# A change to a kernel

A Trainium2 kernel in raw Bass. Each change is traced through the code before it is run; then its result is given, and at the end why.

## The inputs

From the reference program:

~~~python
D_MODEL = 1024
BATCH = 1
SEQ = 256
DEPTH = 2
A_HEAD_DIM = 64
A_HEADS = D_MODEL // A_HEAD_DIM
DILATED_PAIRS = ((128, 1), (512, 4), (2048, 16))
DBLK = 128
MLA_HEADS = D_MODEL // 64
Q_RANK = 3 * D_MODEL // 8
KV_RANK = D_MODEL // 4
NOPE_DIM = 64
ROPE_DIM = 32
QK_DIM = NOPE_DIM + ROPE_DIM
V_DIM = 64
QBLK = 128
ROPE_THETA = 10000.0
N_EXPERTS = 64
N_GROUPS = 8
TOPK_GROUPS = 4
TOP_K = 6
EXPERT_DIM = D_MODEL // 4
SHARED_DIM = D_MODEL // 4
ROUTED_SCALE = 2.5
EXPERT_BLOCK = 256
NORM_EPS = 1e-6
kernel_name = 'yoco_dilated_mla_moe_adaln_block'
_drawn_inputs = setup_inputs
def setup_inputs(seed: int = 0) -> dict:
    key = jax.random.key(seed)
    ks = jax.random.split(key, 40)
    ctr = [0]
    def nxt():
        ctr[0] += 1
        return ks[ctr[0] - 1]
    f32 = jnp.float32
    D = D_MODEL
    n_a, n_b = _layer_split()
    def w(shape, fan_in, scale=1.0):
        return jax.random.normal(nxt(), shape, f32) * (scale * fan_in ** -0.5)
    def gain(shape):
        return 1.0 + 0.05 * jax.random.normal(nxt(), shape, f32)
    def small(shape, s):
        return s * jax.random.normal(nxt(), shape, f32)
    x = jax.random.normal(nxt(), (BATCH, SEQ, D), f32)
    c = jax.random.normal(nxt(), (BATCH, D), f32)
    pos = (jnp.arange(SEQ, dtype=jnp.int32)[None, :]
           + jax.random.randint(nxt(), (BATCH, 1), 0, 64, dtype=jnp.int32))
    return {
        'x': x, 'c': c, 'pos': pos,
        'ada_w': w((DEPTH, D, 6 * D), D, 0.5),
        'ada_b': small((DEPTH, 6 * D), 0.05),
        'norm1_g': gain((DEPTH, D)),
        'norm2_g': gain((DEPTH, D)),
        'a_w_qkv': w((n_a, D, 3 * A_HEADS * A_HEAD_DIM), D),
        'a_q_norm': gain((n_a, A_HEAD_DIM)),
        'a_k_norm': gain((n_a, A_HEAD_DIM)),
        'a_w_o': w((n_a, A_HEADS * A_HEAD_DIM, D), A_HEADS * A_HEAD_DIM),
        'kv_ada_w': w((D, 2 * D), D, 0.5),
        'kv_ada_b': small((2 * D,), 0.05),
        'kv_norm_g': gain((D,)),
        'kv_w_down': w((D, KV_RANK + ROPE_DIM), D),
        'kv_latent_norm': gain((KV_RANK,)),
        'kv_w_uk': w((KV_RANK, MLA_HEADS * NOPE_DIM), KV_RANK),
        'kv_w_uv': w((KV_RANK, MLA_HEADS * V_DIM), KV_RANK),
        'kv_k_norm': gain((QK_DIM,)),
        'b_w_dq': w((n_b, D, Q_RANK), D),
        'b_q_latent_norm': gain((n_b, Q_RANK)),
        'b_w_uq': w((n_b, Q_RANK, MLA_HEADS * QK_DIM), Q_RANK),
        'b_q_norm': gain((n_b, QK_DIM)),
        'b_w_o': w((n_b, MLA_HEADS * V_DIM, D), MLA_HEADS * V_DIM),
        'moe_w_router': w((DEPTH, D, N_EXPERTS), D),
        'moe_router_bias': small((DEPTH, N_EXPERTS), 0.01),
        'moe_w_gate_up': w((DEPTH, N_EXPERTS, D, 2 * EXPERT_DIM), D),
        'moe_w_down': w((DEPTH, N_EXPERTS, EXPERT_DIM, D), EXPERT_DIM),
        'moe_shared_gate_up': w((DEPTH, D, 2 * SHARED_DIM), D),
        'moe_shared_down': w((DEPTH, SHARED_DIM, D), SHARED_DIM),
    }
def setup_inputs(seed=0):
    import zlib
    import numpy as np
    out = dict(_drawn_inputs(seed))
    spreads = {}
    factors = {'kv_norm_g': 4.284,
     'kv_latent_norm': 3.358,
     'kv_k_norm': 5.584,
     'b_q_latent_norm': 4.97,
     'b_q_norm': 7.57}
    for name, (base, spread) in spreads.items():
        noise = np.random.default_rng([zlib.crc32(name.encode()), seed]).standard_normal(out[name].shape)
        drawn = base * np.exp(spread * noise) if base else spread * noise
        out[name] = __import__('jax').numpy.asarray(drawn.astype(out[name].dtype))
    for name, factor in factors.items():
        out[name] = (out[name] * factor).astype(out[name].dtype)
    return out
~~~

## The kernel

This version passes the check below. Parts that the changes do not touch are left out, as marked.

~~~python
import itertools
from contextlib import ExitStack
import numpy as np
import concourse.bass as bass
from concourse import mybir
P = 128
F32 = mybir.dt.float32
F32R = mybir.dt.float32r
I32 = mybir.dt.int32
ALU = mybir.AluOpType
ACT = mybir.ActivationFunctionType
AX_X = mybir.AxisListType.X
N = 256
NT = N // P
D = 1024
KT = D // P
H = 16
HD = 64
# ... lines 19 to 42 left out
SC = 3 * P
# ... lines 44 to 54 left out
        for s0 in range(0, width, tile):
# ... lines 56 to 103 left out
def assign_units():
    turn_of = {turn: i for i, turn in enumerate(reading_order())}
    def turn_read(item):
        kind, j, half = item
# ... lines 108 to 115 left out
    for p in range(2, NP):
        loads.append([item for item in weight_items(p) if item not in unit] + ([SHARED] if p == SHARED_DOWN - 1 else []))
        for item in loads[-1]:
            i = min(range(len(free)), key=lambda i: free[i])
            _, u = free.pop(i)
# ... lines 121 to 131 left out
NCONST = _at
# ... lines 133 to 167 left out
def build(nc: bass.Bass, t: dict, out: bass.AP):
    with ExitStack() as ctx:
        sems = {}
        def sem(name):
            if name not in sems:
                sems[name] = ctx.enter_context(nc.semaphore(name))
            return sems[name]
        def sb(name, shape, dt=F32, scope=ctx):
            return scope.enter_context(nc.sbuf_tensor(name, shape, dt))
        bank = [ctx.enter_context(nc.psum_tensor(f"bank{i}", [P, 512], F32)) for i in range(8)]
        x = sb("x", [P, NT, D])
        xn = sb("xn", [P, NT, D])
        hT = sb("hT", [P, KT, N])
        gate_all = sb("gate", [P, 3, D])
        gate = gate_all[:, 1:3, :]
# ... lines 183 to 189 left out
        cst = sb("cst", [P, NCONST])
# ... lines 191 to 205 left out
        def col(name, i=0, n=1, rows=P):
            return vcol[0:rows, VR[name][0] + i:VR[name][0] + i + n]
        with ExitStack() as early:
            rows_a = sb("rows_a", [P, P], scope=early)
            rows_b = sb("rows_b", [P, P], scope=early)
        with ExitStack() as att:
            qT = sb("qT", [P, H, N], scope=att)
            kT = sb("kT", [P, H, N], scope=att)
            v_sb = sb("v_sb", [P, NT, D], scope=att)
# ... lines 215 to 229 left out
            with ExitStack() as heads:
                s_sb = sb("s_sb", [P, 4, SC], scope=heads)
                p_sb = sb("p_sb", [P, 4, SC], scope=heads)
                pT_sb = sb("pT_sb", [P, 4, SC], scope=heads)
# ... lines 234 to 255 left out
            hkvT = qT[:, 0:8, :]
# ... lines 257 to 298 left out
        junk = sb("junk", [P, D])
# ... lines 300 to 407 left out
        def slot(name):
            i = number[name]
            _, _, k, n = chunks[i]
# ... lines 411 to 438 left out
        def _(sp):
            def load_chunks(names):
                for name in names:
                    i = number[name]
                    _, src, k, n = chunks[i]
# ... lines 444 to 454 left out
            def gate_bias(l, g):
                c0 = (2 + 3 * g) * D
                sp.dma_start(gate[:, g, :], t["ada_b"][l:l + 1, c0:c0 + D].broadcast_to([P, D])).then_inc(sem("gate_in"), 16)
            def unit_load(l, item, e=None):
# ... lines 459 to 463 left out
                elif u == 12:
                    sp.wait_ge(sem("xT_ps"), 4 * (2 * l + 2))
# ... lines 466 to 471 left out
                if item == SHARED:
                    dst, src = down_of(l, item), by_rows(t["moe_shared_down"][l])
                elif kind == "gu":
                    dst, src = gu_half(l, j, half), gu_src[l](e)[:, half * KT // 2:(half + 1) * KT // 2, :]
                else:
                    dst, src = down_of(l, item), dn_src[l](e)
                sp.dma_start(dst, src).then_inc(sem(f"unit_in{u}"), 16)
# ... lines 479 to 494 left out
            for l in range(2):
                if l == 0:
# ... lines 497 to 504 left out
                    sp.wait_ge(sem("rows_zero"), 1)
                    for dst, src in ROWS_B:
                        sp.dma_start(dst, src).then_inc(sem("rows_b_in"), 16)
# ... lines 508 to 510 left out
                    sp.dma_start(cst[:, NCONST_A:NCONST], t["consts"][:, NCONST_A:NCONST]).then_inc(sem("mask_in"), 16)
# ... lines 512 to 526 left out
                    sp.wait_ge(sem("xT_ps"), 4)
# ... lines 528 to 541 left out
                    sp.dma_start(ropeg[:, 0, :], t["b_q_norm"][0:1, HD:QK].broadcast_to([P, ROPE])).then_inc(sem("router_in"), 16)
# ... lines 543 to 569 left out
                for items in LOADS:
# ... lines 571 to 577 left out
                    if items is LOADS[-1]:
# ... lines 579 to 612 left out
        def _(pe):
# ... lines 614 to 617 left out
            def used(name, ins):
                ins.then_inc(sem(f"chunk_used{ring_of(number[name])}"), 1)
            def mm(o, a, b, first, last):
# ... lines 621 to 627 stand in the diff
                    for kk in range(2):
                        for ti in range(NT):
                            k = 2 * j + kk
                            last = tr(bank[j][:, kk * N + ti * P:kk * N + (ti + 1) * P], xn[:, ti, k * P:(k + 1) * P])
                    last.then_inc(sem("xT_ps"), 1)
                if n == 3:
# ... lines 634 to 639 stand in the diff
                pe.wait_ge(sem("row_sb"), ADA_TURN[g] + 1)
                for m in range(4):
                    last = mm(bank[7][:, m:m + 13:4], row_of[g][:, m * P:(m + 1) * P], const("quarters"), True, True)
                last.then_inc(sem("ada_ps"), 1)
            def ada_sums(g):
                pe.wait_ge(sem("mod_sb"), ADA_TURN[g])
                pe.wait_ge(sem("gate_sb"), GATES_BY[g])
# ... lines 647 to 653 left out
                for q in range(4):
                    last = mm(bank[7][32 * q:32 * q + 1, :], const("ones")[:, 0:1], sums[:, q * 512:(q + 1) * 512], True, True)
                last.then_inc(sem("ada_sums"), 1)
            def ada_steps(g, k0, k1):
                if k0 == 0:
                    pe.wait_ge(sem("mod_sb"), ADA_TURN[g])
                    pe.wait_ge(sem("gate_sb"), GATES_BY[g])
                for k in range(k0, k1):
                    w = use(("ada", g, k))
                    for q in range(4):
                        last = mm(bank[7][32 * q:32 * q + 1, :], csilu[:, k:k + 1], w[:, 0, q * 512:(q + 1) * 512], k == 0,
                                  k == KT - 1)
                    used(("ada", g, k), last)
            def gate_half(n, half, b=7):
# ... lines 668 to 670 left out
                if n != 1 and b == 7:
                    pe.wait_ge(sem("gate_sb"), 2 * n + half)
                mm(bank[b][:, :], const("quarters")[:, q:q + 1].broadcast_to([P, P]), row_of[g][:, :], True, True)\
                    .then_inc(sem("gate_ps"), 1)
            def attention(l, q_of, k_of):
                heads, pairs = H * l, H // 2 * l
                def scores(g):
                    if g >= 2:
                        pe.wait_ge(sem("s_ready"), heads + 2 * g - 2)
                    for c0, c1, kn in ((0, P, P), (P, SC, N)):
                        for h in (2 * g, 2 * g + 1):
                            last = mm(bank[h % 4][:, c0:c1], q_of(h)[:, c0:c0 + P], k_of(h)[:, 0:kn], True, True)
                    last.then_inc(sem("s_ps"), 1)
                def p_transposes(h):
                    pe.wait_ge(sem("p_norm"), heads + h + 1)
                    if h >= 2:
                        pe.wait_ge(sem("pT_sb"), heads + h - 1)
                    for c in range(3):
                        last = tr(bank[4 + h % 2][:, c * P:(c + 1) * P], p_sb[:, h % 4, c * P:(c + 1) * P])
                    last.then_inc(sem("pT_ps"), 1)
                def values(g):
# ... lines 692 to 702 stand in the diff
                    for k in range(k0, k1):
                        pe.wait_ge(sem("o_sb"), pairs + k + 1)
                        for ti in range(NT):
                            last = nc.tensor.matmul(bank[WO_BANK[0]][:, ti * N:(ti + 1) * N], hT[:, k, ti * P:(ti + 1) * P], w[:, k, :],
                                                    start=k == 0 and ti == 0, stop=k == KT - 1, skip_group_check=True)
                    if k1 == KT:
                        used(("wo", l, 0), last)
                for g in range(H // 2 + 3):
                    if g < H // 2:
                        scores(g)
                        if l == 0 and g == 0:
                            ada_columns(2)
# ... lines 715 to 723 stand in the diff
                            for half in range(2):
                                mm(bank[6 + half][:, :], const("ones"), diag[:, 4 * half:4 * half + 4, :]
                                   .rearrange("p k n -> p (k n)"), True, True).then_inc(sem("gate_ps"), 1)
                    if g == 3:
                        pe.wait_ge(sem("gate_sb"), 2 * l + 4)
                    if g == H // 2:
# ... lines 730 to 732 left out
                    if g == H // 2 + 1:
                        first_output(4, 5)
                    if 2 <= g < H // 2 + 2:
# ... lines 736 to 739 left out
                    if g == H // 2 + 1:
                        first_output(5, 6)
                first_output(6, KT)
                for c in range(1, 4):
# ... lines 744 to 748 left out
                    for ti in range(NT):
                        for k in range(KT):
                            last = mm(bank[WO_BANK[c]][:, ti * N:(ti + 1) * N], hT[:, k, ti * P:(ti + 1) * P], w[:, k, :],
                                      k == 0, k == KT - 1)
                    if c < 3:
                        used(("wo", l, c), last)
# ... lines 755 to 766 stand in the diff
                            last = nc.tensor.matmul(bank[4][:, ti * E:(ti + 1) * E], hT[:, k, ti * P:(ti + 1) * P],
                                                    w_router[:, k, :], start=k == 0 and ti == 0, stop=k == KT - 1,
                                                    skip_group_check=True)
                last.then_inc(sem("logits"), 1)
                for j in range(4):
                    ti, half = j // 2, j % 2
                    for k in range(4):
                        last = tr(bank[j][:, k * P:(k + 1) * P], hT[:, 4 * half + k, ti * P:(ti + 1) * P])
                    last.then_inc(sem("h_ps"), 1)
                def shared_gate_up(j, f, b):
                    w = use(("sgu", l, j))
                    for k in range(KT):
                        last = mm(bank[b][:, f * N:(f + 1) * N], w[:, k, f * P:(f + 1) * P], hT[:, k, :], k == 0, k == KT - 1)
                    if f == FE // P - 1:
                        used(("sgu", l, j), last)
                pe.wait_ge(sem("gate_sb"), 6 * l + 2)
# ... lines 783 to 785 left out
                mm(bank[4][:, 0:E], const("tri"), chosen[:, 0, :], True, True)
                mm(bank[4][:, E:2 * E], const("ones"), chosen[:, 0, :], True, False)
                mm(bank[4][:, E:2 * E], const("tri"), chosen[:, 1, :], False, True).then_inc(sem("ranks"), 1)
                for ti in range(NT):
                    mm(bank[5][0:E, 0:E], const("ones")[:, 0:E], chosen[:, ti, :], ti == 0, ti == NT - 1)
                for ti in range(NT):
                    last = mm(bank[5][0:E, E:E + 1], chosen[:, ti, :], const("ones")[:, 0:1], ti == 0, ti == NT - 1)
                last.then_inc(sem("ranks"), 1)
                shared_gate_up(0, 1, 6)
                def gather_half(i, half, banks=(4, 7)):
                    pe.wait_ge(sem(f"sel_ready{l}"), i + 1)
                    for kk in range(4):
                        o = bank[banks[kk // 2]][:, (kk % 2) * N:(kk % 2 + 1) * N]
                        for ti in range(NT):
                            for h in (h_hi, h_lo):
                                last = mm(o, h[:, ti, 4 * half + kk, :], sel[:, ti, :], ti == 0 and h is h_hi,
                                          ti == NT - 1 and h is h_lo)
                    last.then_inc(sem(f"gath_done{l}"), 1)
                def gather_pair(p):
                    pe.wait_ge(sem(f"sel_ready{l}"), p - (NP - NP // 2 - 1))
                    for k in range(KT):
                        o = bank[4 if k < 4 else 7][:, (k % 4) * P:(k % 4 + 1) * P]
                        for ti in range(NT):
                            for h in (h_hi, h_lo):
                                last = mm(o, h[:, ti, k, :], sel[:, ti, 0:P], ti == 0 and h is h_hi, ti == NT - 1 and h is h_lo)
# ... lines 811 to 843 left out
                def weights_transposed(turn, at):
                    pe.wait_ge(sem(f"selw_ready{l}"), turn)
# ... lines 846 to 871 left out
                def shared_down():
                    pe.wait_ge(sem("sh_h"), l + 1)
                    pe.wait_ge(sem("shared_gated"), l + 1)
                    for ti in range(NT):
                        for half in range(2):
                            for f in range(2):
                                last = nc.tensor.matmul(bank[2 * ti + half][:, :], sh_h[:, f, ti * P:(ti + 1) * P],
                                                        down_of(l, SHARED)[:, f, half * 512:(half + 1) * 512], start=False, stop=False,
                                                        skip_group_check=True)
# ... lines 881 to 891 left out
                mm(bank[1][0:1, 0:E], const("row")[0:E, :], hot[:, :], True, True).then_inc(sem("tables_ps"), 1)
# ... lines 893 to 904 left out
                mm(bank[1][0:1, 132:133], flag[:, 3:4], const("ones")[0:E, 0:1], True, True).then_inc(sem("tables_ps"), 1)
# ... lines 906 to 926 left out
                mm(bank[5][0:1, 384:384 + OVER], const("row")[0:E, :], onehot[:, 4, :], True, True).then_inc(sem("tables_ps"), 1)
# ... lines 928 to 956 left out
                with pe.If(trips > NP):
                    with pe.Fori(NP, trips) as p:
# ... lines 959 to 963 left out
                        for k in range(KT):
                            for u in range(2):
                                last = mm(bank[5][u * C:(u + 1) * C, :], xg[l][0][:, k, u * C:(u + 1) * C],
# ... lines 967 to 971 left out
                        for half in range(2):
                            for f in range(2):
                                for u in range(2):
                                    last = mm(bank[6 + half][u * C:(u + 1) * C, :], hhT[:, f, u * C:(u + 1) * C],
# ... lines 976 to 978 left out
            def first_transposes(j):
                if j == 3:
                    pe.wait_ge(sem("hT_dve"), 1)
# ... lines 982 to 985 left out
                last.then_inc(sem("xT_ps"), 1)
            def block_sums(j):
# ... lines 988 to 990 left out
                for k in range(2):
                    for q in range(4):
                        last = nc.tensor.matmul(bank[7][32 * q:32 * q + 1, :], csilu[:, 2 * q + k:2 * q + k + 1],
                                                ada_0[j][:, 2 * q + k, :, :].rearrange("p s n -> p (s n)"), start=k == 0,
                                                stop=k == 1, skip_group_check=True)
                last.then_inc(sem("ada_0_used"), 1)
            def block_columns(j):
                pe.wait_ge(sem("row_sb"), j + 1)
                for m in range(4):
                    last = mm(bank[7][:, m:m + 1], ada_row[:, m * P:(m + 1) * P], const("strips"), True, True)
                last.then_inc(sem("ada_ps"), 1)
            def qkv_block(j, cs):
                pe.wait_ge(sem("hT_dve"), j + 1)
                pe.wait_ge(sem(f"qkv_in{j}"), 16)
                for c in cs:
                    for ti in range(NT):
                        for k in range(2):
                            last = nc.tensor.matmul(bank[c][:, ti * N:(ti + 1) * N], hT[:, 2 * j + k, ti * P:(ti + 1) * P],
                                                    qkv_rows[j][:, k, c * N:(c + 1) * N], start=j == 0 and ti == 0 and k == 0,
                                                    stop=j == 3 and k == 1, skip_group_check=True)
                    if j == 3:
# ... lines 1012 to 1027 stand in the diff
                    first_transposes(3)
                if j < 3:
                    block_sums(j + 1)
# ... lines 1031 to 1046 left out
            for c in range(4, 12):
# ... lines 1048 to 1052 left out
                for ti in range(NT):
                    for k in range(KT):
                        last = mm(bank[QKV_BANK[c % 5]][:, ti * N:(ti + 1) * N], hT[:, k, ti * P:(ti + 1) * P], w[:, k, :],
# ... lines 1056 to 1068 left out
            pair = lambda tt: (lambda h: tt[HD * (h % 2):HD * (h % 2) + HD, h // 2, :])
# ... lines 1070 to 1073 left out
            def down_to(name, b, n):
                w = use(name)
                src = hkvT if name[0] == "kvd" else hT
                for ti in range(NT):
                    for k in range(KT):
                        last = mm(bank[b][:, ti * n:(ti + 1) * n], src[:, k, ti * P:(ti + 1) * P], w[:, k, :],
                                  k == 0, k == KT - 1)
                used(name, last)
            def up_row(src, w, kn, n, ti, banks):
                for half, b in enumerate(banks):
                    for k in range(kn):
                        last = mm(bank[b][:, 0:n], src[:, k, ti * P:(ti + 1) * P], w[:, k, half * n:(half + 1) * n],
                                  k == 0, k == kn - 1)
                return last
            def up(name, src, kn, n, banks):
                w = use(name)
                for ti in range(NT):
                    last = up_row(src, w, kn, n, ti, banks[ti])
# ... lines 1092 to 1097 stand in the diff
                for ti in range(NT):
                    last = tr(bank[0][:, kk * N + ti * P:kk * N + (ti + 1) * P], lat_kv[:, ti, kk * P:(kk + 1) * P])
            last.then_inc(sem("latT_ps"), 1)
# ... lines 1101 to 1123 left out
            for g in range(8):
                pe.wait_ge(sem("qk_norm"), g // 2 + 2)
                for side, (src, b) in enumerate(((q_sb, 0), (k_sb, 2))):
# ... lines 1127 to 1146 left out
        def _(act):
# ... lines 1148 to 1150 left out
            def copy(o, i, **kw):
                return nc.scalar.activation(o, i, ACT.Copy, **kw)
            act.dma_start(c_col[:, :], t["c"].rearrange("b (p k) -> p (b k)", p=P))\
               .then_inc(sem("c_in"), 16)
            act.dma_start(cst[:, 0:NCONST_A], t["consts"][:, 0:NCONST_A]).then_inc(sem("const_in"), 16)
            for dst, src in ROWS_A:
                act.dma_start(dst, src).then_inc(sem("rows_in"), 16)
            act.wait_ge(sem("c_in"), 16)
            nc.scalar.activation(csilu[:, :], c_col[:, :], ACT.Silu).then_inc(sem("csilu"), 1)
            def norm_root(n):
                if n == 0:
                    act.wait_ge(sem("x_in"), 16)
                    act.wait_ge(sem("const_in"), 16)
                    for ti in range(NT):
                        link(A, nc.scalar.activation(hT[:, 0:D // N, :].rearrange("p k n -> p (k n)"), x[:, ti, :], ACT.Square,
# ... lines 1166 to 1186 left out
            def ada_rows(g):
                if g in SUMS_TURN:
                    act.wait_ge(sem("ada_sums"), SUMS_TURN[g])
                if g == 6:
                    after(("ada", g, KT - 1))
                copy(row_of[g][:, :], bank[7][:, :]).then_inc(sem("row_sb"), 1)
            def norm(n, outs):
                norm_root(n)
# ... lines 1195 to 1217 stand in the diff
                            if h >= 4:
                                act.wait_ge(sem("pT_ps"), heads + h - 3)
                            for ti, (c0, c1) in enumerate(((0, P), (P, SC))):
# ... lines 1221 to 1235 stand in the diff
                nc.scalar.activation(score[:, :, :].rearrange("p t e -> p (t e)"), bank[4][:, 0:NT * E], ACT.Sigmoid)\
                    .then_inc(sem("score"), 1)
                for j in range(4):
                    act.wait_ge(sem("h_ps"), 4 * l + j + 1)
                    copy(interleaved(h_hi, j), in_order(bank[j])).then_inc(sem("h_act"), 1)
                def gathered(i, half, banks=(4, 7)):
                    act.wait_ge(sem(f"gath_done{l}"), 2 * i + half + 1)
                    for b in (1, 0):
                        k = 4 * half + 2 * b
                        last = copy(xg[l][i % 2][:, k:k + 2, :].rearrange("p k c -> p (k c)"), bank[banks[b]][:, :])
# ... lines 1246 to 1251 left out
                def y_high(p):
                    for half in range(2):
                        c = slice(half * 512, (half + 1) * 512)
                        act.wait_ge(sem(f"y_gated{l}"), 2 * p + 1 + half)
                        copy(y_hi[:, c], bank[6 + half][:, :]).then_inc(sem(f"y_act{l}"), 1)
# ... lines 1257 to 1272 left out
                with act.If(trips > NP):
                    with act.Fori(NP, trips) as p:
                        act.wait_ge(sem(f"gath_done{l}"), p + 1)
                        for b, k in ((7, 4), (4, 0)):
                            last = copy(xg[l][0][:, k:k + 4, 0:P], bank[b][:, :].rearrange("p (k c) -> p k c", c=P))
# ... lines 1278 to 1280 left out
                if l == 1:
                    for half in range(2):
                        act.wait_ge(sem("routed"), 4 * l + 2 * half + 2)
                        c = slice(half * 512, (half + 1) * 512)
                        copy(x[:, 1, c], bank[2 + half][:, :]).then_inc(sem("x_act"), 1)
            for j in range(4):
                act.wait_ge(sem("ada_0_used"), j + 1)
                copy(ada_row[:, :], bank[7][:, :]).then_inc(sem("row_sb"), 1)
            for c in range(12):
                if c == 8:
                    ada_rows(1)
# ... lines 1292 to 1295 left out
                if c < 8:
# ... lines 1297 to 1301 left out
                    nc.scalar.activation(srt[:, c, :], ssq[:, c, :], ACT.Sqrt, bias=eps_c, scale=1.0 / HD)\
                        .then_inc(sem("srt"), 1)
                if c >= 4:
# ... lines 1305 to 1307 left out
                    if b < 4:
                        copy(qT[:, 2 * b:2 * b + 2, :].rearrange("p k n -> p (k n)"), src, scale=qk_gain[:, 0:1])\
                            .then_inc(sem("qkT_sb"), 1)
                    else:
                        copy(kT[:, 2 * b - 8:2 * b - 6, :].rearrange("p k n -> p (k n)"), src).then_inc(sem("qkT_sb"), 1)
            ada_rows(2)
            attention(0)
# ... lines 1315 to 1321 stand in the diff
                link(A, nc.scalar.activation(junk[:, 0:KVR], lat_kv[:, ti, :], ACT.Square, accum_out=small[:, 8 + ti:9 + ti]))
            nc.scalar.activation(small[:, 14:16], small[:, 8:10], ACT.Sqrt, bias=eps_c, scale=1.0 / KVR)\
                .then_inc(sem("lat_rt"), 1)
            act.wait_ge(sem("latT_ps"), 1)
            for kk in range(2):
                last = copy(lat_kvT[:, kk, :], bank[0][:, kk * N:(kk + 1) * N], scale=col("kv_latent_norm", kk))
            last.then_inc(sem("latT_sb"), 1)
            act.wait_ge(sem("lat_raw"), 2)
            for ti in range(NT):
                link(A, nc.scalar.activation(junk[:, 0:QR], lat_q[:, ti, :], ACT.Square, accum_out=small[:, 10 + ti:11 + ti]))
# ... lines 1332 to 1334 left out
            for kk in range(3):
                last = copy(lat_qT[:, kk, :], bank[1 + kk // 2][:, (kk % 2) * N:(kk % 2 + 1) * N],
                            scale=col("b_q_latent_norm", kk))
# ... lines 1338 to 1348 left out
            for j in range(4):
                after(("uq", 1, j))
                heads = slice(4 * j, 4 * j + 4)
                copy(q_sb[:, 1, heads, :], bank[2 * (j % 2) + 1][:, 0:QW].rearrange("p (h d) -> p h d", d=QK))\
# ... lines 1353 to 1356 left out
                nc.scalar.activation(junk[:, 0:2 * QW].rearrange("p (t h d) -> p t h d", t=NT, d=QK), q_sb[:, :, heads, :],
# ... lines 1358 to 1360 left out
            for ti in range(NT):
                copy(v_sb[:, ti, 512:1024], bank[4 + 2 * ti + 1][:, :]).then_inc(sem("up_act"), 1)
            for g in range(8):
                act.wait_ge(sem("mT_ps"), 2 * g + 1)
                copy(qT[0:QK, 2 * g:2 * g + 2, :].rearrange("p k n -> p (k n)"), bank[g % 2][0:QK, :], scale=qk_gain[0:QK, 1:2])\
                    .then_inc(sem("mT_act"), 1)
                if g == 4:
                    ada_rows(4)
            attention(1)
            norm(3, ((3, 72, hT),))
            experts(1)
        @block.vector
        def _(dve):
            V = ["dve", 0, dve]
            v = nc.vector
            def after(name):
# ... lines 1377 to 1382 stand in the diff
                dve.wait_ge(sem("ada_ps"), ADA_TURN[g] + 1)
                v.tensor_tensor(mod[:, 16 * g:16 * g + 16], bank[7][:, 0:16], bias, ALU.add).then_inc(sem("mod_sb"), 1)
                dve.wait_ge(sem("mod_sb"), ADA_TURN[g] + 1)
                if a is not None:
                    v.scalar_tensor_tensor(out=amp[:, a, :], in0=mod[:, s0:s0 + 8], scalar=1.0, in1=gain, op0=ALU.add,
                                           op1=ALU.mult).then_inc(sem("amp"), 1)
            def gate_half(n, half, b=7):
                dve.wait_ge(sem("gate_in"), 16 * min(2 * (n // 2 + 1), 3))
                dve.wait_ge(sem("gate_ps"), 2 * n + half + 1)
                gh = gate[:, n % 2, half * 512:(half + 1) * 512]
                v.tensor_tensor(gh, bank[b][:, :], gh, ALU.add).then_inc(sem("gate_sb"), 1)
# ... lines 1394 to 1433 left out
            def norm(n, outs):
                if n != 2:
                    g = ADA_IN_WO[n // 2]
                    dve.wait_ge(sem("ada_sums"), SUMS_TURN[g])
                    v.tensor_copy(row_of[g][:, :], bank[7][:, :]).then_inc(sem("row_sb"), 1)
                norm_scale(n)
                if n == 1:
                    modulation(3, 2, 56, col("norm1_g", 8, 8))
# ... lines 1442 to 1455 stand in the diff
                    if g == 1 and l == 0:
                        modulation(2, 1, 32, col("norm2_g", 0, 8))
                    if g == 2 and l == 0:
                        gate_half(1, 0, 6)
                        gate_half(1, 1, 7)
# ... lines 1461 to 1468 stand in the diff
                        if g >= 2:
                            dve.wait_ge(sem("p_ready"), heads + 2 * g - 2)
                        if l == 0:
                            for h in both:
                                slope = float(np.exp2(np.float32(-8.0 * (h + 1) / H)))
# ... lines 1474 to 1476 left out
                        for h in both:
                            src, mask = (s_sb[:, h % 4, :], const("logcount")) if l == 0 else (bank[h % 4], const("causal"))
                            for ti, (c0, c1) in enumerate(((0, P), (P, SC))):
                                last = v.tensor_tensor_reduce(out=s_sb[:, h % 4, c0:c1], in0=src[:, c0:c1],
                                                              in1=mask[:, c0:c1], scale=1.0, scalar=-3e38, op0=ALU.add,
                                                              op1=ALU.max, accum_out=smax[:, h, ti:ti + 1])
# ... lines 1483 to 1488 stand in the diff
                        link(V, v.reciprocal(rsum[:, 2 * g - 2:2 * g, :], lsum[:, 2 * g - 2:2 * g, :]))
                        for h in both:
                            for ti, (c0, c1) in enumerate(((0, P), (P, SC))):
                                last = v.tensor_scalar(p_sb[:, h % 4, c0:c1], p_sb[:, h % 4, c0:c1], rsum[:, h, ti:ti + 1],
                                                       None, ALU.mult)
                            last.then_inc(sem("p_norm"), 1)
                dve.wait_ge(sem("gate_sb"), 4 * l + 2)
                steps = iter(range(KT))
                for c in range(4):
                    for _ in range((3, 2, 2, 1)[c]):
# ... lines 1499 to 1503 left out
                    gj = junk[:, (c % 2) * 512:(c % 2) * 512 + 512].rearrange("p (t n) -> p t n", t=NT)
                    link(V, v.tensor_tensor(gj, bank[WO_BANK[c]][:, :].rearrange("p (t n) -> p t n", t=NT),
                                            gate[:, 0:1, c * N:(c + 1) * N].broadcast_to([P, NT, N]), ALU.mult))
                    xs = x[:, :, c * N:(c + 1) * N]
                    v.tensor_tensor(xs, xs, gj, ALU.add).then_inc(sem("x_part"), 1)
            def experts(l):
# ... lines 1510 to 1621 left out
                def outputs(p):
# ... lines 1623 to 1626 left out
                    for half in range(2):
                        dve.wait_ge(sem(f"down_done{l}"), 2 * p + 1 + half)
                        c = slice(half * 512, (half + 1) * 512)
                        v.scalar_tensor_tensor(out=bank[6 + half][:, :], in0=bank[6 + half][:, :], scalar=w_slot[:, :],
                                               in1=gate[:, 1, c], op0=ALU.mult, op1=ALU.mult).then_inc(sem(f"y_gated{l}"), 1)
# ... lines 1632 to 1636 left out
                dve.wait_ge(sem("gate_sb"), 4 * l + 4)
# ... lines 1638 to 1688 left out
            for j in range(4):
                ks = slice(2 * j, 2 * j + 2)
                dve.wait_ge(sem("ada_ps"), j + 1)
                v.tensor_tensor(shift_scale[:, :, ks], bank[7][:, 0:4].rearrange("p (s k) -> p s k", s=2),
                                col("ada_b", 0, 16).rearrange("p (s k) -> p s k", s=2)[:, :, ks], ALU.add).then_inc(sem("mod_sb"), 1)
# ... lines 1694 to 1697 left out
                dve.wait_ge(sem("xT_ps"), j + 1)
# ... lines 1699 to 1702 left out
                last.then_inc(sem("hT_dve"), 1)
# ... lines 1704 to 1715 left out
            for c in range(12):
                turns = iter(BY_DVE.get(c, ()))
                if c == 9:
                    modulation(1)
# ... lines 1720 to 1738 left out
                if c < 8:
                    dve.wait_ge(sem("sq"), c + 1)
                    v.tensor_reduce(ssq[:, c, :], sq[:, c % 2, :].rearrange("p (g d) -> p g d", d=HD), AX_X, ALU.add)\
# ... lines 1742 to 1748 left out
                    v.tensor_tensor(qkn[:, c % 4, :].rearrange("p (g d) -> p g d", d=HD),
                                    bank[QKV_BANK[c % 5]][:, :].rearrange("p (g d) -> p g d", d=HD),
                                    srs[:, c, :].unsqueeze(2).broadcast_to([P, 8, HD]), ALU.mult).then_inc(sem("qkv_sb"), 1)
                else:
                    dve.wait_ge(sem("qkv_ps"), c + 1)
                    v.tensor_copy(v_sb[:, :, (c - 8) * N:(c - 7) * N], bank[QKV_BANK[c % 5]][:, :].rearrange("p (t n) -> p t n", t=NT))\
                        .then_inc(sem("qkv_sb"), 1)
                for g, k in turns:
                    ada_step(g, k)
# ... lines 1758 to 1764 stand in the diff
            after(("kvd", 1, 1))
            v.tensor_copy(flat(kpe[:, :, :]), bank[5][:, 0:NT * ROPE]).then_inc(sem("lat_raw"), 1)
            ada_4_steps(4, 5)
            def latent_norm(n, lat, s0):
                dve.wait_ge(sem("lat_rt"), n + 1)
                link(V, v.reciprocal(small[:, s0 + 4:s0 + 6], small[:, s0:s0 + 2]))
                for ti in range(NT):
                    last = v.tensor_scalar(lat[:, ti, :], lat[:, ti, :], small[:, s0 + 4 + ti:s0 + 5 + ti], None, ALU.mult)
# ... lines 1773 to 1778 left out
            for n, (f, a) in enumerate(((cos, 0), (sin, 1), (sin, 0), (cos, 1))):
                last = v.tensor_tensor(rope_q[:, n, :, :], f, gain_q[:, a:a + 1, :].broadcast_to([P, NT, half_r]), ALU.mult)
            link(V, last)
            def rotate(a, b, fs, shape):
# ... lines 1783 to 1786 left out
                for n, (m, f) in enumerate(zip((a, b, a, b), fs)):
# ... lines 1788 to 1803 left out
            link(V, v.tensor_reduce(hs_row(1), xn[:, :, :].rearrange("p t (h d) -> p (t h) d", d=HD), AX_X, ALU.add))
            v.tensor_tensor(hs_rs[:, 1, :, :], hs_rs[:, 1, :, :], small[:, 12:14].unsqueeze(2).broadcast_to([P, NT, H]), ALU.add)\
# ... lines 1806 to 1839 left out
            for ti in range(NT):
                v.tensor_copy(v_sb[:, ti, 0:512], bank[4 + 2 * ti][:, :]).then_inc(sem("up_dve"), 1)
# ... lines 1842 to 1851 left out
        def _(pool):
            nc.gpsimd.memset(rows_b[:, :], 0.0).then_inc(sem("rows_zero"), 1)
# ... lines 1854 to 1870 left out
~~~

## The check

Each version is built for the chip and then run in the instruction-level simulator with its race detector on. The run must end, and the outputs must be finite and agree with the reference within bounds. A version can fail by a data race, a semaphore race, a deadlock, NaN or inf, wrong values, a read of memory that it has not written, or a refusal by the build. The simulator fills memory that was never written with NaN and refuses most reads of bytes that still belong to an earlier tile.

## Change 1, to the kernel above

~~~diff
--- before.py
+++ after.py
@@ -621,7 +621,12 @@
                 return nc.tensor.matmul(o, a, b, start=first, stop=last)
             def tr(o, a, rows=P):
                 return nc.tensor.transpose(o, a, const("ident")[0:rows, 0:rows])
+            def fill(n, w=None):
+                w = cst if w is None else w
+                for _ in range(n):
+                    mm(bank[5][:, 0:N], w[:, 0:P], w[:, 0:N], True, True)
             def norm_transposes(n):
+                fill(8 if n == 2 else 1)
                 for j in range(4):
                     if j % 2 == 0:
                         pe.wait_ge(sem("xn_ready"), 2 * n + 1 + j // 2)
@@ -634,6 +639,7 @@
                     gate_half(3, 0)
                     gate_half(3, 1, 6)
                 if n == 2:
+                    fill(2)
                     pe.wait_ge(sem("hT_dve"), 2 * n + 4)
                     pe.wait_ge(sem("hT_act"), 2 * n)
             def ada_columns(g):
@@ -692,11 +698,10 @@
                     pe.wait_ge(sem("pT_sb"), heads + 2 * g + 2)
                     if g >= 1:
                         pe.wait_ge(sem("o_sb"), pairs + g)
-                    for ti, q0, c0 in ((0, 0, 0), (1, P, N)):
+                    for q, c, ti in ((0, 0, 0), (1, 1, 0), (1, 2, 1)):
                         for u, h in enumerate((2 * g, 2 * g + 1)):
-                            last = nc.tensor.matmul(bank[6][u * HD:(u + 1) * HD, q0:N], v_sb[:, ti, h * HD:(h + 1) * HD],
-                                                    pT_sb[:, h % 4, c0:c0 + N - q0], start=ti == 0, stop=ti == 1,
-                                                    skip_group_check=True)
+                            last = mm(bank[6][u * HD:(u + 1) * HD, q * P:(q + 1) * P], v_sb[:, ti, h * HD:(h + 1) * HD],
+                                      pT_sb[:, h % 4, c * P:(c + 1) * P], c < 2, c != 1)
                     last.then_inc(sem("o_ps"), 1)
                 def first_output(k0, k1):
                     w = use(("wo", l, 0))
@@ -715,9 +720,9 @@
                         if l == 0 and g == 1:
                             gate_half(1, 0, 6)
                             gate_half(1, 1, 7)
-                        if l == 0 and 2 <= g < 6:
-                            ada_steps(6, 2 * g - 4, 2 * g - 2)
-                        if l == 0 and g == 6:
+                        if l == 0 and 3 <= g < 7:
+                            ada_steps(6, 2 * g - 6, 2 * g - 4)
+                        if l == 0 and g == 7:
                             ada_columns(6)
                         if l == 1 and g == 1:
                             pe.wait_ge(sem("diag"), 1)
@@ -755,12 +760,12 @@
                     else:
                         last.then_inc(sem("wo_ps"), 1)
                 ada_sums(ADA_IN_WO[l])
+                fill(2)
                 ada_columns(ADA_IN_WO[l])
             def experts(l):
-                n = 2 * l + 1
                 pe.wait_ge(sem("router_in"), 16 * (5 + l))
-                for j, (ready, turn) in enumerate((("hT_dve", 2 * n + 3), ("hT_act", 2 * n - 1), ("hT_dve", 2 * n + 4),
-                                                   ("hT_act", 2 * n))):
+                for j, (ready, turn) in enumerate((("hT_dve", 6 * l + 5), ("hT_act", 6 * l + 1), ("hT_dve", 6 * l + 6),
+                                                   ("hT_act", 6 * l + 2))):
                     pe.wait_ge(sem(ready), turn)
                     for k in (2 * j, 2 * j + 1):
                         for ti in range(NT):
@@ -1012,16 +1017,19 @@
                         last.then_inc(sem("qkv_ps"), 1)
                     elif c == 3:
                         last.then_inc(sem("qkv_rows_used"), 1)
+            pe.wait_ge(sem("bank_zero"), 2)
+            fill(12, junk)
             pe.wait_ge(sem("const_in"), 16)
             pe.wait_ge(sem("rows_in"), 16 * len(ROWS_A))
             tr(bank[0][:, 0:P], rows_a[:, :]).then_inc(sem("vcol_ps"), 1)
+            fill(5)
             pe.wait_ge(sem("csilu"), 1)
-            pe.wait_ge(sem("bank_zero"), 1)
             block_sums(0)
             pe.wait_ge(sem("xn_ready"), 2)
             for j in range(3):
                 first_transposes(j)
             block_columns(0)
+            fill(3)
             for j in range(4):
                 qkv_block(j, (0,))
                 if j == 0:
@@ -1092,6 +1100,8 @@
                 used(name, last)
             down_to(("kvd", 1, 0), 4, KVR)
             down_to(("kvd", 1, 1), 5, ROPE)
+            pe.wait_ge(sem("hT_dve"), 10)
+            pe.wait_ge(sem("hT_act"), 6)
             down_to(("dq", 1, 0), 6, 256)
             pe.wait_ge(sem("lat_n"), 1)
             for kk in range(2):
@@ -1195,23 +1205,17 @@
                 if n != 2:
                     nc.scalar.activation(small[:, 34:35], eps_c, ACT.Sigmoid)
                 act.wait_ge(sem("amp"), AMP_TURN[n])
-                for j in (1, 3):
-                    act.wait_ge(sem("xT_ps"), 4 * n + j + 1)
-                    for a, s0, dst in outs:
+                for a, s0, dst in outs:
+                    for j in (1, 3):
+                        act.wait_ge(sem("xT_ps"), 4 * n + j + 1)
                         for kk in range(2):
                             k = 2 * j + kk
                             last = nc.scalar.activation(dst[:, k, :], bank[j][:, kk * N:(kk + 1) * N], ACT.Identity,
                                                         bias=mod[:, s0 + k:s0 + k + 1], scale=amp[:, a, k:k + 1])
-                    last.then_inc(sem("hT_act"), 1)
+                        last.then_inc(sem("hT_act"), 1)
             def attention(l):
                 heads, pairs = H * l, H // 2 * l
-                for g in range(H // 2 + 3):
-                    if l == 0 and g == 6:
-                        ada_rows(6)
-                    if l == 1 and g == 2:
-                        for half in range(2):
-                            act.wait_ge(sem("gate_ps"), 4 + half + 1)
-                            copy(gate[:, 0, half * 512:(half + 1) * 512], bank[6 + half][:, :]).then_inc(sem("gate_sb"), 1)
+                def exponentials(g):
                     if g < H // 2:
                         for h in (2 * g, 2 * g + 1):
                             act.wait_ge(sem("s_ready"), heads + h + 1)
@@ -1221,15 +1225,32 @@
                                 last = nc.scalar.activation(p_sb[:, h % 4, c0:c1], s_sb[:, h % 4, c0:c1], ACT.Exp,
                                                             bias=nmax[:, h, ti:ti + 1], accum_out=lsum[:, h, ti:ti + 1])
                             last.then_inc(sem("p_ready"), 1)
+                def turned(g):
                     if 2 <= g < H // 2 + 2:
                         if g >= 4:
                             act.wait_ge(sem("o_ps"), pairs + g - 3)
                         for h in (2 * g - 4, 2 * g - 3):
                             act.wait_ge(sem("pT_ps"), heads + h + 1)
                             copy(pT_sb[:, h % 4, :], bank[4 + h % 2][:, 0:SC]).then_inc(sem("pT_sb"), 1)
+                def output(g):
                     if g >= 3:
                         act.wait_ge(sem("o_ps"), pairs + g - 2)
                         copy(hT[:, g - 3, :], bank[6][:, 0:N]).then_inc(sem("o_sb"), 1)
+                for g in range(H // 2 + 3):
+                    if l == 0 and g == 7:
+                        ada_rows(6)
+                    if l == 1 and g == 2:
+                        for half in range(2):
+                            act.wait_ge(sem("gate_ps"), 4 + half + 1)
+                            copy(gate[:, 0, half * 512:(half + 1) * 512], bank[6 + half][:, :]).then_inc(sem("gate_sb"), 1)
+                    if l == 1:
+                        turned(g)
+                        output(g)
+                        exponentials(g)
+                    else:
+                        exponentials(g)
+                        turned(g)
+                        output(g)
                 root_table(l)
             def experts(l):
                 act.wait_ge(sem("logits"), l + 1)
@@ -1315,7 +1336,7 @@
             norm(1, ((1, 24, hT),))
             experts(0)
             root_table(2)
-            norm(2, ((2, 48, hT), (4, 96, hkvT)))
+            norm(2, ((4, 96, hkvT), (2, 48, hT)))
             act.wait_ge(sem("lat_raw"), 1)
             for ti in range(NT):
                 nc.scalar.activation(junk[:, 512 + ti * ROPE:512 + (ti + 1) * ROPE], kpe[:, ti, :], ACT.Square, accum_out=small[:, 12 + ti:13 + ti])
@@ -1377,6 +1398,7 @@
                 freed(dve, name)
             def flat(a):
                 return a.rearrange("p a b -> p (a b)")
+            v.memset(junk[:, 0:N], 0.0).then_inc(sem("bank_zero"), 1)
             v.memset(bank[7][:, :], 0.0).then_inc(sem("bank_zero"), 1)
             def modulation(g, a=None, s0=None, gain=None):
                 bias = col("kv_ada_b", 0, 16) if g == 6 else col("ada_b", 16 * g, 16)
@@ -1442,14 +1464,14 @@
                 if n == 3:
                     modulation(5, 3, 80, col("norm2_g", 8, 8))
                 dve.wait_ge(sem("amp"), AMP_TURN[n])
-                for j in (0, 2):
-                    dve.wait_ge(sem("xT_ps"), 4 * n + j + 1)
-                    for a, s0, dst in outs:
+                for a, s0, dst in outs:
+                    for j in (0, 2):
+                        dve.wait_ge(sem("xT_ps"), 4 * n + j + 1)
                         for kk in range(2):
                             k = 2 * j + kk
                             last = v.tensor_scalar(dst[:, k, :], bank[j][:, kk * N:(kk + 1) * N], amp[:, a, k:k + 1],
                                                    mod[:, s0 + k:s0 + k + 1], ALU.mult, ALU.add)
-                    last.then_inc(sem("hT_dve"), 1)
+                        last.then_inc(sem("hT_dve"), 1)
             def attention(l):
                 heads, pairs = H * l, H // 2 * l
                 for g in range(H // 2 + 1):
@@ -1461,8 +1483,6 @@
                     if g == 0 and l == 1:
                         v.tensor_tensor(diag[:, :, :], const("ident").unsqueeze(1).broadcast_to([P, KT, P]),
                                         mod[:, 64:72].unsqueeze(2).broadcast_to([P, KT, P]), ALU.mult).then_inc(sem("diag"), 1)
-                    if g == 7 and l == 0:
-                        modulation(6, 4, 104, col("kv_norm_g", 0, 8))
                     if g < H // 2:
                         both = (2 * g, 2 * g + 1)
                         dve.wait_ge(sem("s_ps"), pairs + g + 1)
@@ -1483,6 +1503,8 @@
                         link(V, last)
                         v.tensor_scalar(nmax[:, 2 * g:2 * g + 2, :], smax[:, 2 * g:2 * g + 2, :], -1.0, None, ALU.mult)\
                             .then_inc(sem("s_ready"), 2)
+                    if g == 7 and l == 0:
+                        modulation(6, 4, 104, col("kv_norm_g", 0, 8))
                     if g >= 1:
                         both = (2 * g - 2, 2 * g - 1)
                         dve.wait_ge(sem("p_ready"), heads + 2 * g)
@@ -1758,7 +1780,7 @@
             attention(0)
             norm(1, ((1, 24, hT),))
             experts(0)
-            norm(2, ((2, 48, hT), (4, 96, hkvT)))
+            norm(2, ((4, 96, hkvT), (2, 48, hT)))
             ada_4_steps(0, 4)
             after(("kvd", 1, 0))
             link(V, v.tensor_copy(flat(lat_kv[:, :, :]), bank[4][:, :]))
~~~

### Trace

1. Hunks in order.
- PE `fill(n, w)`: writes `bank[5][:, 0:256]` with start=True, reads `cst` or another tensor, no increment. Called in `norm_transposes` (8 or 1, and 2 more for n == 2).
- `values`: two matmuls per head become three 128-column ones into `bank[6]`.
- `ada_steps(6, ...)` moves from g 2..5 to g 3..6; `ada_columns(6)` from g 6 to g 7.
- `fill(2)` after `ada_sums`; new `hT_dve`/`hT_act` counts in `experts`.
- Start of PE: wait `bank_zero` 2, `fill(12, junk)`, `fill(5)`, `fill(3)`.
- New PE waits `hT_dve` 10 and `hT_act` 6 before `dq`.
- ACT and DVE `norm`: output loop outside, one increment per output and j; norm(2) does `hkvT` first.
- ACT attention: per-g work split, other order for l == 1; `ada_rows(6)` at g 7.
- DVE: memset of `junk[:, 0:N]`; `modulation(6)` later within g 7.

2. Do the `hT` counts agree? The first stage gives `hT_dve` 4 (`last.then_inc(sem("hT_dve"), 1)` for j 0..3). Norm 1 takes it to 5, 6. Norm 2 now gives 7, 8 for `hkvT` and 9, 10 for `hT`. Norm 3 gives 11, 12. `6 * l + 5`, `6 * l + 6` are 5, 6 and 11, 12. For `hT_act`: norm 1 gives 1, 2; norm 2 gives 3..6; norm 3 gives 7, 8, matching `6 * l + 1`, `6 * l + 2`. The n == 2 wait of 8 and 4 covers all of `hkvT`, and `pe.wait_ge(sem("hT_dve"), 10)` with `hT_act` 6 covers `hT` before `dq`. Banks 0 to 3 are not rewritten before that wait: `kvd` uses 4 and 5.

3. Do the three matmuls in `values` give the same sums? Chunk 0 goes to columns 0:128, chunk 1 starts columns 128:256, chunk 2 adds with `v_sb` ti 1. The old code sent pT columns 0:256 with ti 0 to all 256 output columns and 256:384 with ti 1 to 128:256, the same mapping. The start on chunk 1 clears the bank's bits on the head's two quadrants (the Trainium skill, PSUM page), but columns 0:128 are already finished, and the other head sits on the other two quadrants. Chunk 2 finds its bits set and adds.

4. Can the attention reordering lock? For l == 1, ACT at g does `turned(g)`, `output(g)`, `exponentials(g)`. Output 3 waits for `o_ps` pairs + 1, that is values(0), which needs `pT_sb` heads + 2, made by turned(2). Scores(g) on PE need `s_ready` heads + 2g - 2, from DVE turn g - 2, which in turn leans on exponentials of earlier turns only. At g 8, 9 and 10 there are no exponentials. The exact placing of the values call on PE is left out; nothing printed makes turn g of PE need exponentials(g).

5. Does the shifted ada group lock? PE at g 7 issues scores(7), then `ada_columns(6)` waits for `row_sb`. ACT reaches `ada_rows(6)` at the top of g 7, after needing PE work of g 6 only, including the last `ada_steps(6, 6, 8)`. DVE waits for `ada_ps` after it has posted `s_ready` of g 7. The sequence PE g 6, ACT, PE g 7, DVE has no cycle. The order of chunk reads does not change.

6. Is `fill(12, junk)` supplied? DVE memsets `junk[:, 0:N]`, 256 columns, then `bank[7]`, each adding 1 to `bank_zero`; PE waits for 2 from that one engine. The reads `w[:, 0:P]` and `w[:, 0:N]` lie inside. The operands are F32 in SBUF and the output is one bank's 256 columns. The `cst` fills follow `const_in`; whether NCONST_A is at least 256 is on a line left out. `junk` is allocated after the `early` and `att` scopes close, so it may share bytes with `rows_a`, whose DMA nothing orders with this memset. The allocations between are left out, so this remains a possibility only.

7. Is `bank[5]` idle at each fill? For n == 2 the overflow loop's printed use of bank 5 feeds `hhT`, and the down matmuls read `hhT`. At n == 2 the second fill precedes `kvd` on PE, whose matmuls complete in order. `WO_BANK` and the last expert readers are left out, so those fills are not settled. The fill to test hardest is `fill(3)` at the start.

8. What is alive at `fill(3)`? PE has just run `for j in range(3): first_transposes(j)` and `block_columns(0)`. Each norm transpose group is 2 k by 256 columns, a full bank, as the printed norm loop shows `bank[j][:, kk * N + ...]`; `first_transposes` feeds the same pair of k tiles per j. Three groups are issued with no wait; only `if j == 3: pe.wait_ge(sem("hT_dve"), 1)`. That wait says group 3 reuses the bank of group 0, so three banks hold groups 0, 1, 2.

9. Which three banks? `bank[7]` belongs to `block_sums` and `block_columns`. `qkv_block` accumulates into `bank[c]` for c 0..3 over all four j (`start=j == 0 ...`, `stop=j == 3 ...`), so banks 0 to 3 hold sums from j 0 on. Group 1 is read by DVE only after `dve.wait_ge(sem("ada_ps"), j + 1)` with j = 1, thus after `block_sums(1)`, which follows `qkv_block(0, (0,))`. Groups 1, 2 and then 3 need banks that these sums do not touch: 4, 5 and 6. The bank expression itself is on lines 982 to 985, left out, and so is the call for c 1..3; if that call were held back past the reads of groups 1 and 2, they could sit in 1 to 3.

10. What follows if group 1 or 2 is in bank 5? Its transposes come first on PE; `fill(3)` then writes `bank[5][:, 0:256]` with start=True, replacing the first k tile of the group by products of constants. DVE waits for `xT_ps` j + 1, met before the fill, but also for `ada_ps` j + 1, at least 2, which PE posts after the fill. MATMULs complete in program order (the Trainium skill, TensorE page), so the read is ordered after the overwrite: no race, just the wrong contents. DVE then writes scaled constants into one k tile of `hT`, and the q, k and v projections of layer 0 use them. The numbers are finite.

11. Do `fill(12, junk)` and `fill(5)` share the fault? Both precede the first transposes, which overwrite with their own start, so they harm nothing there.

12. Weighing. Counts, values and attention order hold. The leading fault is `fill(3)` landing on a live transpose group, deterministic if the bank inference of step 9 holds. Behind it stand the possible overlap of `junk` with `rows_a`, a race, and the unseen `WO_BANK`. The forecast is wrong values, with room for a pass because the deciding bank index is not printed.

Verdict before the run: it gives wrong values (chance of passing: 36 in 100).

### Result

The version failed with a data race.

~~~text
RaceCondition: Single-core race (core 0)
WRITE(junk) without proper synchronization with prior op WRITE(rows_b) which is Pool instruction #5, but this WRITE is only synchronized with Pool instructions through #4.
Prior Instruction I-12512 :  PL Memset out=[dt.float32@rows_b_set:[[128, 128], [1, 128]]] mode=Const constant=0  update:S[rows_zero]++1
Current Instruction I-10470 : DVE Memset out=[dt.float32@junk_set:[[1024, 128], [1, 256]]] mode=Const constant=0  update:S[bank_zero]++1
~~~

## Trying a fix

Step 6 found the overlap. The message pairs DVE's memset of `junk[:, 0:N]` with Pool instruction #5, the memset of `rows_b`, while DVE is synchronized with Pool only through #4. `rows_a` likely lies under it too. The fill source needs bytes outside the `early` scope.

~~~diff
--- before.py
+++ after.py
@@ -1019,5 +1019,5 @@
                         last.then_inc(sem("qkv_rows_used"), 1)
             pe.wait_ge(sem("bank_zero"), 2)
-            fill(12, junk)
+            fill(12, hT[:, KT - 1, :])
             pe.wait_ge(sem("const_in"), 16)
             pe.wait_ge(sem("rows_in"), 16 * len(ROWS_A))
@@ -1399,5 +1399,5 @@
             def flat(a):
                 return a.rearrange("p a b -> p (a b)")
-            v.memset(junk[:, 0:N], 0.0).then_inc(sem("bank_zero"), 1)
+            v.memset(hT[:, KT - 1, :], 0.0).then_inc(sem("bank_zero"), 1)
             v.memset(bank[7][:, :], 0.0).then_inc(sem("bank_zero"), 1)
             def modulation(g, a=None, s0=None, gain=None):
~~~

`hT` is allocated for the whole kernel, and the printed first use as scratch touches only its tiles 0 to 3. Tile 7 is next written for group 3, after `xT_ps` 4, which PE posts behind the twelve fills. Both `bank_zero` increments stay. The remaining risks are an unprinted early use of tile 7, and `fill(3)` overwriting a live group in `bank[5]`, which this race may have hidden. Chance of passing: 66 in 100.

The patched version gave wrong values.

~~~text
output 0 (1, 256, 1024): relative error 4.068e-01 (under 2e-2 is asked for); farthest at (0, 214, 669): 1.0201588869094849 for -6.417047500610352
~~~

### A second try, on top of the first

The run shows the first fault gone: no race is reported, and a fault it hid now shows. Output 0 has relative error 4.068e-01. This is likely the overwrite of steps 8 to 10. PE issues groups 0, 1 and 2, then `block_columns(0)`, then `fill(3)`, which writes `bank[5][:, 0:256]`. Group 3 waits for `hT_dve` 1, so three banks hold the groups, likely 4, 5 and 6. DVE reads group j only after `ada_ps` j + 1. For j = 1 PE posts that behind the fill, so DVE reads, in order, a k tile replaced by products of constants. A repair must keep fills off live groups. Ahead of the `xn_ready` wait no group exists, and each later transpose replaces what it covers, whichever bank it uses; dropping the fill would lose more.

~~~diff
--- before.py
+++ after.py
@@ -1026,9 +1026,9 @@
             pe.wait_ge(sem("csilu"), 1)
             block_sums(0)
+            fill(3)
             pe.wait_ge(sem("xn_ready"), 2)
             for j in range(3):
                 first_transposes(j)
             block_columns(0)
-            fill(3)
             for j in range(4):
                 qkv_block(j, (0,))
~~~

With the fills ahead of `first_transposes(0)`, `bank[5]` holds nothing that any engine will read, and whichever group lands there is written later on the same queue. No count, wait or allocation changes, and `cst` is already covered by `const_in`. What remains is that the bank of the groups is inferred: if the wrong values come from another fill or from an unprinted use of `bank[5]`, they will stay. Chance of passing: 82 in 100.

The patched version passed the check.

The pass confirms both moves together: the fill source off the `early` bytes, and `fill(3)` ahead of the transposes. The patched version was not run on a chip. It cures both faults and adds no wait; it gives up the three fills between `block_columns(0)` and the first `qkv_block`. That groups 0, 1 and 2 sit in banks 4, 5 and 6 was guessed at left-out lines; the pass shows that the fill's place mattered, not which group it hit. Dropping `fill(3)` should also do, since nothing reads its result, but that was not run.

## Why change 1 failed

Closing an allocation scope frees the address, not the engines' order; the rule comes from the message and the code. Before the change, no printed use of `junk` comes earlier than the output steps at the end of `attention(0)`.

The runs bear out a second rule: a matmul with start=True replaces what its columns hold, and a reader ordered after it meets no race, so here only the values show it.

The two writes both store zero, but the only printed wait ahead of the DMA of `ROWS_B` is the one for `rows_zero`. A late DVE memset could wipe loaded rows, so a chip could be harmed (not run); the Trainium skill's overview calls unsynchronised access to the same memory a real hazard.

The trace in hindsight. Step 6 stood at the fault and left it: "this remains a possibility only". It suspected the DMA into `rows_a` and did not ask who writes `rows_b`. The printed `nc.gpsimd.memset(rows_b[:, :], 0.0)` is a second unordered writer, and `scope=early` against the default scope of `junk` shows that the bytes are released before `junk` is placed; that `junk` lands on them is known from the message alone, since the allocations between are left out. The memset moves the first use of `junk` to the kernel's start, so the overlap should have been ranked first.

Step 12 put step 10's `bank[5]` overwrite ahead of it. The race stopped the first run, but the fault was there as well: with the race gone the values were wrong, and moving `fill(3)` ahead of the transposes in the patched version made them agree. That bears out the direction of steps 8 to 10, though the bank of each group stays inferred. Steps 2 to 5 hold against the printed lines.

To carry over. When a change moves the first use of a buffer to the start of a kernel, check which earlier allocation scopes freed its addresses, and list every engine and DMA still writing those bytes, against what the new writer waits for. When it adds a matmul whose result nobody reads, check what its bank holds at that point: an ordered overwrite raises no race.
